# A change to a kernel

A Trainium2 kernel in raw Bass. Each change is traced through the code before it is run; then its result is given, and at the end why.

## The inputs

From the reference program:

~~~python
D_MODEL = 1024
BATCH = 1
SEQ = 256
DEPTH = 2
CHUNK = 64
N_META = 16
Q_BLOCK = 128
N_A = max(1, DEPTH // 2)
N_B = DEPTH - N_A
N_HEADS = 8
A_HEAD_DIM = D_MODEL // N_HEADS
A_KV_HEADS = 2
IDX_HEADS = 8
IDX_DIM = 64
TOPK_MAX = 256
A_Q = N_HEADS * A_HEAD_DIM
A_KV = A_KV_HEADS * A_HEAD_DIM
A_IDXQ = IDX_HEADS * IDX_DIM
A_SPLITS = [A_Q, A_Q + A_KV, A_Q + 2 * A_KV, A_Q + 2 * A_KV + A_IDXQ,
            A_Q + 2 * A_KV + A_IDXQ + IDX_DIM]
A_IN = A_Q + 2 * A_KV + A_IDXQ + IDX_DIM + IDX_HEADS
B_HEAD_DIM = D_MODEL // (2 * N_HEADS)
B_V_DIM = 2 * B_HEAD_DIM
B_Q = 2 * N_HEADS * B_HEAD_DIM
B_KV = 2 * N_HEADS * B_HEAD_DIM + N_HEADS * B_V_DIM
REL_BUCKETS = 32
REL_MAX_DIST = 128
D_FF = 2816
CONV_W = 3
EPS = 1e-6
NEG_INF = -1e30
FAR_CHUNK = 1 << 30
N_A_2 = DEPTH // 2
N_B_2 = DEPTH - N_A_2
GMLP_BLOCK = 128
GATE_DIM = 2 * D_MODEL
A_GROUPS = 8
A_GROUP_DIM = GATE_DIM // A_GROUPS
B_HEADS = 8
QK_NOPE = 128
QK_ROPE = 64
V_HEAD = 128
Q_LORA = 384
KV_LORA = 256
def setup_inputs(seed=0):
    out = dict(first_inputs(seed))
    for name, value in second_inputs(seed + 1).items():
        if name != "x":
            out[name + "_2"] = value
    return out
def setup_inputs(seed=0):
    import zlib
    import numpy as np
    out = dict(_drawn_inputs(seed))
    spreads = {}
    factors = {'qn_a': 3.452,
     'kn_a': 3.548,
     'lam_q1': 8.0,
     'conv_b': 4.437,
     'a_ln_v_g_2': 6.651,
     'a_ln_v_b_2': 8.0,
     'b_q_norm_g_2': 8.0,
     'kv_src_norm_g_2': 5.405,
     'kv_a_norm_g_2': 4.799}
    for name, (base, spread) in spreads.items():
        noise = np.random.default_rng([zlib.crc32(name.encode()), seed]).standard_normal(out[name].shape)
        drawn = base * np.exp(spread * noise) if base else spread * noise
        out[name] = __import__('jax').numpy.asarray(drawn.astype(out[name].dtype))
    for name, factor in factors.items():
        out[name] = (out[name] * factor).astype(out[name].dtype)
    return out
~~~

## The kernel

This version passes the check below. Parts that the changes do not touch are left out, as marked.

~~~python
import numpy as np
import concourse.bass as bass
from concourse import mybir
from contextlib import ExitStack
F32 = mybir.dt.float32
F32R = mybir.dt.float32r
I32 = mybir.dt.int32
ALU = mybir.AluOpType
ACT = mybir.ActivationFunctionType
AX = mybir.AxisListType
P = 128
D = 1024
DT = D // P
META = 16
T = META + 256
TOK = {"A": (META, META + P), "B": (META + P, T), "M": (0, META)}
TT = {"A": 0, "B": 1, "M": 2}
# ... lines 18 to 21 left out
UPT = 2 * FT
# ... lines 23 to 28 left out
EPS = 1e-6
NEG = -1e30
TAKEN = -3e38
R = 4
LR = 3
# ... lines 34 to 46 left out
C_ID, C_SWAP, C_INV, C_HS, C_SIGN = 0, 128, 256, 257, 259
# ... lines 48 to 62 left out
ST = {s.name: s for s in STAGES}
# ... lines 64 to 75 left out
SPLITS = {"in": 0, "up0": 8, "kvb": 16, "qb": 24, "up1": 32, "gv": 40, "gu": 40, "mlp0": 48,
# ... lines 77 to 86 left out
def build(nc, x, meta, table, w_in_a, w_o_a, w_kv_b, w_q_b, w_o_b, w_up, w_down, a_w_in, a_w_s,
          a_b_s, a_w_out, b_w_q_a, b_w_q_b, b_w_o, kv_w_a, kv_w_b, mlp_w1, mlp_w2, positions,
          vecs, lams, consts, onehot, out):
    with ExitStack() as ctx:
        def sb(name, shape, dt=F32):
            return ctx.enter_context(nc.sbuf_tensor(name, shape, dt))
        def sem(name):
            return ctx.enter_context(nc.semaphore(name))
# ... lines 95 to 102 left out
        vbuf = sb("vbuf", [P, 5248])
        skew = sb("skew", [P, 3200])
# ... lines 105 to 107 left out
        ones = sb("ones", [P, P])
        neg_half = sb("neg_half", [P, 48])
        acc, sq_t = sb("acc", [P, T]), sb("sq_t", [P, T])
        rb = sb("rb", [P, T])
        small = sb("small", [P, 390])
        bank = [ctx.enter_context(nc.psum_tensor(f"bank{i}", [P, 512], F32)) for i in range(8)]
        stream, misc = bank[:4], bank[4:]
# ... lines 115 to 117 left out
        ident = cst[:, C_ID:C_ID + P]
# ... lines 119 to 121 left out
        sk = skew[:, 0:8 * T].rearrange("p (h x) -> p h x", h=8)
# ... lines 123 to 125 left out
        aoh, aol = wide(wide_h, 2176, 8, T), wide(wide_l, 2176, 8, T)
# ... lines 127 to 136 left out
        def rcol(inst, tt, what=None):
            return (rn_all if what is None else what)[:, 3 * inst + tt:3 * inst + tt + 1]
        fq_a = cols(48)
        fk_a = cols(48)
        mx, nm, sm, ri = cols(4 * 8), cols(4 * 8), cols(4 * 8), cols(4 * 8)
        osq, of = cols(24), cols(24)
        gqk = cols(2)
        gsub = cols(1)
        lnst = cols(8)
        S = {k: sem(k) for k in (
            "x_loaded consts_loaded params_loaded table_loaded lam_loaded rel_stored skew_loaded "
            "params2_loaded pos_loaded hi_ready lo_ready block_done tile_read x_turned "
            "x_hi x_lo squares stat_sums mean_sq rnorm rb_sums rb_ready "
            "dve_step pool_step setup_dve rel_sums lam_prod lam_sums lam_exp lam_ready "
            "out_turned out_copied out_stored").split()}
        raw_loaded = [sem(f"raw_loaded{i}") for i in range(R)]
        steps = {"dve": 0, "pool": 0}
        def done(eng, ins, which):
            steps[which] += 1
            ins.then_inc(S[which + "_step"], 1)
            eng.wait_ge(S[which + "_step"], steps[which])
# ... lines 158 to 239 left out
        vn_b = vbuf[:, 2176:5248].rearrange("p (t c) -> p t c", t=3)
        on_b = vbuf[:, 0:2048].rearrange("p (t h c) -> p t h c", t=2, h=8)
# ... lines 242 to 246 left out
        on_meta, sq_meta = (qk_flat[:, 1024 * k:1024 * (k + 1)]
                            .rearrange("p (h c) -> p h c", h=8) for k in range(2))
# ... lines 249 to 255 left out
        lg = scr[:, 0:1632].rearrange("p (r m t) -> p r m t", r=LR, m=2)
        pt = scr[:, 1632:2400].rearrange("p (r b c) -> p r b c", r=2, b=3)
# ... lines 258 to 266 left out
        meta_col = cols(16)
# ... lines 268 to 275 left out
        (wi_turned, idx_relu, rel_read, idx_sc, a_sq, a_ssq, v_turned, fk_ready, v_read, fk_spread,
         kn_ready, b_sq, b_ssq, vb_read, vb_turned, fkb_ready, kb_ready, fkb_spread, ob_scaled,
         ob_hi, ob_lo, ob_turned, ob_fac, ws_turned, ws_ready, ws_summed, v_normed, sv_read, sv_done,
         gp_gelu, gp_prod, gp_hi, gp_lo, c_ssq, c_sqd, c_hi, c_lo, kp_copied, swapped, fkv_ready,
         fkv_spread, rotated, hg_ready, fk_sum, fq_sum, ln_var, ln_rstd, rot_ang, rot_sin, q_padded,
# ... lines 281 to 286 stand in the diff
        def fac(buf, r, tt):
            return buf[:, 3 * r + tt:3 * r + tt + 1]
        def facs(buf, r0, n, tt):
            return buf[:, 3 * r0 + tt:3 * (r0 + n - 1) + tt + 1:3]
        att_sems = [sem("att_" + k) for k in (
            "products logits exps probs turned copied outputs out_hi out_lo "
            "meta_products meta_logits meta_exps meta_probs meta_turned meta_copied meta_outputs "
            "meta_out_hi meta_out_lo meta_even meta_read").split()]
# ... lines 295 to 301 stand in the diff
                 self.mo0, self.mo, self.meven, self.mread) = att_sems
            def keys(self, qt):
                lo = META if self.name == "c" else 0
                return lo, TOK[qt][1]
# ... lines 306 to 308 left out
        def half_heads(att, buf, r0, tt=None):
            v = buf[:, 0:24 * att.maps].rearrange("p (m x) -> p m x", m=att.maps)
            if tt is None:
                return v[:, :, 3 * r0:3 * (r0 + 4)]
            return v[:, :, 3 * r0 + tt:3 * (r0 + 3) + tt + 1:3]
        def half_columns(att, n):
            return neg_half[:, 0:att.maps * n].rearrange("p (m x) -> p m x", m=att.maps)
        att_a, att_b, att_c = Att("a", 1, 0, 0, 1), Att("b", 2, 16, 1, 5),\
            Att("c", 1, 32, 2, 8)
# ... lines 318 to 326 stand in the diff
        INDEX = {6: [0, 1], 7: [2, 3, 4], 8: [5, 6, 7], 9: [8, 9], 10: [10, 11], 11: [12, 13],
                 12: [14, 15]}
        def INDEX_BANK(n):
            return misc[n % 3] if n < 8 else misc[n % 2]
# ... lines 331 to 346 stand in the diff
                if peel:
# ... lines 348 to 357 left out
        def _(sp):
# ... lines 359 to 382 left out
        def _(pe):
# ... lines 384 to 415 left out
            def from_x(s, t0=0):
                base = SPLITS[s.name]
                def ready(k):
                    pe.wait_ge(S["x_lo"], base + k + 1)
# ... lines 420 to 427 left out
            def from_heads(att, t0=0):
# ... lines 429 to 434 stand in the diff
            def stat_sums(inst, t0):
# ... lines 436 to 465 left out
            def logits(att, q_of, u):
                hh, qt = att.units[u]
                lo, hi = att.keys(qt)
# ... lines 469 to 478 stand in the diff
                    for x_, (qv, kv) in enumerate(pairs):
                        ins = pe.matmul(LG_BANK[u % 2][0][:, lo:hi],
                                        qv[:, TOK[qt][0]:TOK[qt][1]], kv[:, lo:hi],
                                        start=x_ == 0,
                                        stop=x_ == len(pairs) - 1 and att.name != "a")
                    if att.name == "a":
                        pe.wait_ge(keep_ready, TT[qt] + 1)
                        ins = pe.matmul(LG_BANK[u % 2][0][:, lo:hi], ident_r,
                                        keep[:, TT[qt], lo:hi], start=False, stop=True)
                ins.then_inc(att.qk, 1)
            def keep_warm(dst, n):
                for _ in range(n):
                    pe.matmul(dst[:, 0:T], xh[:, 0, 0:P], xh[:, 1, :], start=True, stop=True)
# ... lines 492 to 502 stand in the diff
                hh, qt = att.units[v]
# ... lines 504 to 510 stand in the diff
                    ins = pe.matmul(dst, a, c, start=x_ == 0, stop=x_ == len(bls) - 1)
                ins.then_inc(att.pv, 1)
            def attention(att, q_of, v_of, after_first=None):
# ... lines 514 to 521 left out
                for u in range(n + 1):
# ... lines 523 to 528 left out
                    if u == 11 and own_meta:
                        meta_outputs(att, v_of)
                    if u >= 1:
# ... lines 532 to 566 stand in the diff
                        for hh in range(e, H, 2):
                            qv, kv = q_of(hh, m)[0]
# ... lines 569 to 571 left out
                    if e == 0:
                        ins.then_inc(att.meven, 1)
                        pe.wait_ge(att.meven, att.meta + 1)
                ins.then_inc(att.mq, 1)
            def meta_turn(att):
                pe.wait_ge(att.mp, att.meta + 1)
                for hh in range(H):
                    ins = pe.transpose(META_TP[att.name][0:META, META * hh:META * (hh + 1)],
# ... lines 580 to 610 stand in the diff
                    pe.transpose(bk[:, P * x_:P * (x_ + 1)], ident, ident)
# ... lines 612 to 770 left out
            def qk_padded(u, m):
                hh = att_b.units[u][0]
# ... lines 773 to 780 stand in the diff
            s = ST["gv"]
# ... lines 782 to 936 left out
        SECOND = {"kvb": ("ln_attn_g", 8, {g: [g] for g in range(8)}, 24),
                  "kva": ("norm_mix_g", 8, {0: [0, 1, 2, 3], 1: [4, 5, 6, 7]}, 64)}
        @block.scalar
        def _(act):
# ... lines 941 to 962 left out
            def second(s, g):
                name, off, by, base = SECOND[s.name]
                for c in by.get(g, []):
                    act.wait_ge(S["tile_read"], s.t0)
                    act.activation(xbh[:, c, :], h[:, c, :], ACT.Copy,
                                   scale=vcol(name, None, 0, off + c)).then_inc(S["x_hi"], 1)
            def exps(att, u):
                hh, qt = att.units[u]
                lo, hi = att.keys(qt)
                act.wait_ge(att.l, att.base + u + 1)
                for m in range(att.maps):
                    k = 2 * (u % 16) + m
                    ins = act.activation(lg[:, u % LR, m, lo:hi], lg[:, u % LR, m, lo:hi],
                                         ACT.Exp, bias=nm[:, k:k + 1], scale=-1.0,
                                         accum_out=sm[:, k:k + 1])
                ins.then_inc(att.e, 1)
            def turned(att, v):
                nb = len(att.blocks(att.units[v][1]))
# ... lines 981 to 987 stand in the diff
                for m in range(att.maps):
# ... lines 989 to 991 left out
            def meta_turned(att):
                act.wait_ge(att.mt, att.meta + 1)
                act.activation(pt_m[0:META, :, :],
                               META_TP[att.name][0:META, 0:P].rearrange("p (h t) -> p h t", h=8),
                               ACT.Copy).then_inc(att.mpt, 1)
            def attention(att):
                n = len(att.units)
                own_meta = att.name != "c"
                for u in range(-2, n + 1):
# ... lines 1001 to 1008 left out
                    if u == 12 and own_meta:
                        act.wait_ge(att.mpv, att.meta + 1)
                        act.activation(aoh[:, :, 0:META],
                                       META_LG["a"][0][:, 0:P].rearrange("p (h t) -> p h t", h=8),
                                       ACT.Copy).then_inc(att.mo0, 1)
                    if u >= 2 and u % 2 == 0:
# ... lines 1015 to 1017 left out
                        act.wait_ge(att.pv, att.base + u)
                        act.activation(aoh[:, hh:hh + 2, lo:hi],
# ... lines 1020 to 1049 stand in the diff
            act.dma_start(table_sb[0:32, :], table).then_inc(S["table_loaded"], 16)
            act.dma_start(lam_sb[0:64, :], lams).then_inc(S["lam_loaded"], 16)
# ... lines 1052 to 1054 left out
            for c in range(DT):
                act.wait_ge(S["x_turned"], c + 1)
                act.activation(xh[:, c, :], X_BANK[c][:, 0:T], ACT.Copy,
                               scale=vcol("ln_attn_g", None, 0, c)).then_inc(S["x_hi"], 1)
# ... lines 1059 to 1138 left out
            def kvb_after(s, i, g):
                second(s, g)
                if g < 8:
                    read(s, i, g)
                    if g >= 4:
                        act.wait_ge(b_ssq, g - 3)
# ... lines 1145 to 1147 left out
            def qb_after(s, i, g):
                read(s, i, g)
                act.wait_ge(b_ssq, 8 + g - 3)
                act.activation(u_ring[:, g % 4, :], qk[:, QB_ORDER[g], :], ACT.Square)\
# ... lines 1152 to 1163 stand in the diff
            def gv_after(s, i, g):
                act.wait_ge(S["block_done"], s.n0 + 4 * (g + 1))
                act.wait_ge(S["rnorm"], 5)
                for q in range(2):
                    act.activation(vv[:, q, 512 * g:512 * (g + 1)],
                                   stream[(s.t0 + 2 * g + q) % R][:, :], ACT.Gelu,
                                   scale=rcol(4, q)).then_inc(S["tile_read"], 1)
            stage("gv", gv_after)
            def high_product(c):
                act.wait_ge(gp_prod, c + 1)
                act.activation(wide_h[:, 256 * c:256 * (c + 1)], c_ring[:, c % 4, META:T],
                               ACT.Copy).then_inc(gp_hi, 1)
# ... lines 1176 to 1249 left out
        def _(pool):
            def rsqrt(buf_out, buf_in, n, wait, value, sig):
                pool.wait_ge(wait, value)
                pool.tensor_tensor(buf_out, buf_in, neg_half[:, 0:n], ALU.pow).then_inc(sig, 1)
# ... lines 1254 to 1286 left out
                    pool.tensor_copy(high, gated).then_inc(ffn["hi"], 1)
# ... lines 1288 to 1308 left out
            def tile_factors(att, k):
                f = half_heads(att, fq_a, 4, TT["MAB"[k]])
                pool.wait_ge(fq_sum, att.fq + k + 1)
                pool.tensor_tensor(f, f, half_columns(att, 4), ALU.pow).then_inc(fq_ready, 1)
                pool.wait_ge(fq_ready, att.fq + k + 1)
# ... lines 1314 to 1323 left out
            def masked_bias(qt, half):
# ... lines 1325 to 1331 left out
                pool.tensor_tensor(dst, sk[:, 4 * half:4 * half + 4, o:o + hi],
                                   g.to_broadcast([P, 4, hi]), ALU.mult).then_inc(bias_ready, 1)
            def pad_queries(u):
                hh, qt = att_b.units[u]
                e = 64 * (hh % 2)
                pool.wait_ge(S["tile_read"], ST["qb"].t0 + min(2 * (hh // 2) + 2, 8))
                if u >= 2:
                    pool.wait_ge(att_b.qk, att_b.base + u - 1)
                for m in range(2):
                    ins = pool.tensor_copy(q_pad[e:e + 64, u % 2, m, :],
# ... lines 1342 to 1351 stand in the diff
            pool.dma_start(rel_rows.rearrange("(h x) -> h x", h=8), rel_sb[0:8, :])\
# ... lines 1353 to 1365 left out
            pool.wait_ge(fq_sum, att_a.fq)
# ... lines 1367 to 1372 left out
            masked_bias("B", 0)
            masked_bias("B", 1)
# ... lines 1375 to 1392 stand in the diff
            token_squares("down1", META)
# ... lines 1394 to 1417 left out
        def _(dve):
# ... lines 1419 to 1484 left out
            def second(s, g):
                name, off, by, base = SECOND[s.name]
                for c in by.get(g, []):
                    dve.wait_ge(S["x_hi"], base + c + 1)
                    dve.scalar_tensor_tensor(xbl[:, c, :], h[:, c, :],
                                             vcol(name, None, 0, off + c),
                                             xbh[:, c, :].bitcast(F32),
                                             ALU.mult, ALU.subtract).then_inc(S["x_lo"], 1)
            def softmax_scores(att, u, score_of):
                hh, qt = att.units[u]
                lo, hi = att.keys(qt)
                dve.wait_ge(att.qk, att.base + u + 1)
# ... lines 1497 to 1503 stand in the diff
                dve.wait_ge(att.e, att.base + v + 1)
                done(dve, dve.reciprocal(ri[:, k:k + att.maps], sm[:, k:k + att.maps]), "dve")
                return k
            def softmax_norm(att, v):
# ... lines 1508 to 1510 left out
                p0 = lg[:, v % LR, 0, lo:hi]
                dve.tensor_scalar(p0, p0, ri[:, k:k + 1], None, ALU.mult).then_inc(att.p, 1)
# ... lines 1513 to 1521 stand in the diff
                                         ALU.mult, ALU.add).then_inc(att.p, 1)
            def attention(att, score_of, beside):
                n = len(att.units)
                own_meta = att.name != "c"
                for u in range(n + 4):
                    if own_meta and u in (4, 8):
                        dve.wait_ge(fq_ready, att.fq + 1 + u // 4)
# ... lines 1529 to 1537 left out
                    if u >= 5 and u % 2 == 1:
# ... lines 1539 to 1541 left out
                        dve.wait_ge(att.oh, att.ob + w + 1)
                        dve.tensor_tensor(aol[:, hh:hh + 2, lo:hi],
                                          PV_BANK[w % 2][:, 0:2 * P]
# ... lines 1545 to 1564 stand in the diff
                dve.wait_ge(fq_ready, att.fq + 1)
                lms = [lg_m[0:META, m, :, :] for m in range(att.maps)]
# ... lines 1567 to 1571 left out
                ins.then_inc(att.mread, 1)
                dve.wait_ge(att.mread, att.meta + 1)
# ... lines 1574 to 1664 left out
            def query_sums(att, half):
                for tt in "MAB":
                    f = half_heads(att, fq_a, 4 * half, TT[tt])
                    ins = dve.tensor_scalar(f, half_heads(att, misc[2 + half], 4 * half, TT[tt]),
                                            e_scaled[:, TT[tt]:TT[tt] + 1], None, ALU.add)
                    if half == 1 or tt == "B":
                        ins.then_inc(fq_sum, 1)
# ... lines 1672 to 1808 left out
            up(0)
# ... lines 1810 to 1815 stand in the diff
                                            misc[g % 2][0:n, P * TT[tt]:P * TT[tt] + P],
# ... lines 1817 to 1837 left out
            def qb_after(s, i, g):
# ... lines 1839 to 1846 left out
                if g == 5:
                    dve.wait_ge(b_ssq, 12)
                    query_sums(att_b, 0)
                for j in KEY_TILES.get(g, []):
                    key_b(j)
# ... lines 1852 to 1917 stand in the diff
            def gv_after(s, i, g):
# ... lines 1919 to 2129 left out
    two = lambda v: np.concatenate([v.reshape(-1), v.reshape(-1)])
# ... lines 2131 to 2143 left out
    arrays.update(vecs=vecs, lams=lams, consts=consts, onehot=onehot)
# ... lines 2145 to 2158 left out
~~~

## The check

Each version is built for the chip and then run in the instruction-level simulator with its race detector on. The run must end, and the outputs must be finite and agree with the reference within bounds. A version can fail by a data race, a semaphore race, a deadlock, NaN or inf, wrong values, a read of memory that it has not written, or a refusal by the build. The simulator fills memory that was never written with NaN and refuses most reads of bytes that still belong to an earlier tile. The race detector takes semaphore waits and drains, with what follows from them, as order. Queue order serves between TensorE's matmuls and transposes, except in the row-tile case below; on another engine it does not order a compute instruction's write after an earlier compute instruction's read, whatever the distance. It also counts as data races, when nothing orders them, two engines on one PSUM bank and 32-partition quadrant, reads included; two matmuls from different row tiles of one tiling mode into one bank and quadrant; and two Pool instructions in which different Q7 cores both read or both write the same 16 partitions, the cores being counted from each operand's start partition. A wait on an engine's compute instruction covers its earlier compute instructions. Most reads of SBUF or PSUM bytes last written under another tensor's name are refused, padding included.

## Change 1, to the kernel above

~~~diff
--- before.py
+++ after.py
@@ -281,6 +281,11 @@
          idx_used, ob_sum, skew_masked) = [sem(k) for k in names]
         fq_ready, half_added = sem("fq_ready"), sem("half_added")
         x_kept, x_squared = sem("x_kept"), sem("x_squared")
+        bias_b_ready, inv_b_ready, vb_zeroed = [sem(k) for k in
+                                                "bias_b_ready inv_b_ready vb_zeroed".split()]
+        om_squared, om_summed, om_mean, om_fac, om_spread, om_copied, om_scaled, om_hi = [
+            sem(k) for k in ("om_squared om_summed om_mean om_fac om_spread om_copied om_scaled "
+                             "om_hi").split()]
         keep_ready, bias_ready, fq_negated, roots_ready = [sem(k) for k in "keep_ready bias_ready fq_negated roots_ready".split()]
         ffn = {k: sem(f"ffn_{k}") for k in ("cin", "ca", "cd", "silu", "gated", "hi", "lo")}
         mlp = {k: sem(f"mlp_{k}") for k in ("hi", "sq", "lo")}
@@ -295,7 +300,8 @@
         class Att:
             def __init__(self, name, maps, base, meta, fq):
                 self.name, self.maps, self.base, self.meta, self.fq = name, maps, base, meta, fq
-                self.ob = {"a": 0, "b": 8, "c": 24}[name]
+                self.ob = {"a": 0, "b": 8, "c": 16}[name]
+                self.lows = {"a": 0, "b": 8, "c": 8}[name]
                 self.units = [(hh, qt) for qt in "AB" for hh in range(H)]
                 (self.qk, self.l, self.e, self.p, self.t, self.pt, self.pv, self.oh,
                  self.ol, self.mq, self.ml, self.me, self.mp, self.mt, self.mpt, self.mpv,
@@ -318,9 +324,9 @@
         ssq_bank = misc[2]
         def att_done(eng, att):
             if att.name == "b":
-                eng.wait_ge(ob_lo, 5)
+                eng.wait_ge(ob_lo, 4)
             else:
-                eng.wait_ge(att.ol, att.ob + 8)
+                eng.wait_ge(att.ol, att.lows + 8)
             if att.name == "a":
                 eng.wait_ge(att.mo, att.meta + 1)
         SKEW_IN = 16 * P // SHIFTS
@@ -331,16 +337,30 @@
         KEY_TILES = {2: [0], 3: [1], 4: [2, 3], 5: [4, 5], 6: [6, 7]}
         ROTARY_TILES = {1: [0, 1], 2: [2, 3]}
         FIRST_BLOCKS = {1: 0, 3: 1, 7: 2}
-        TURNED_B = [("A", 0, 4, stream[2]), ("A", 4, 4, stream[3]), ("M", 0, 8, misc[2]),
-                    ("B", 0, 4, misc[0]), ("B", 4, 4, misc[1])]
+        OUT_GROUPS = [("A", 0, 4), ("A", 4, 4), ("B", 0, 4), ("B", 4, 2), ("B", 6, 2)]
+        LOWS_DONE = [1, 2, 3, 5, 6]
+        META_LOW_DONE = 4
+        TURNS_B = list(range(10)) + ["g0", 10, 11, 12, 13, "g1", 14, 15, "g2", "g3", "g4"]
+        bias_b = [[skew[:, 2176:2448], skew[:, 2448:2720]], [skew[:, 2720:2992], acc[:, :]]]
+        squares_junk, inv_b = skew[:, 2992:3120], skew[:, 3120:3168]
+        meta_sq, meta_fac = sq_t[:, 0:P], sq_t[:, P:2 * P]
+        meta_out = vbuf[:, 2048:2176]
         LG_BANK = [[misc[0], misc[1]], [stream[2], stream[3]]]
         X_BANK = stream + misc
         TP_BANK = [misc[2], misc[3]]
         PV_BANK = [stream[0], stream[1]]
-        META_LG = {"a": [misc[1]], "b": [stream[0], stream[1]]}
-        META_TP = {"a": stream[3], "b": stream[1]}
+        META_LG = {"a": [misc[1]], "b": [stream[2], stream[3]]}
+        META_TP = {"a": stream[3], "b": stream[2]}
+        META_OUT, META_SUM = misc[0], misc[1]
         bias_a = {"A": vbuf[:, 0:8 * 144].rearrange("p (h x) -> p h x", h=8),
                   "B": vbuf[:, 2944:2944 + 8 * T].rearrange("p (h x) -> p h x", h=8)}
+        def turn_bank_b(item):
+            return TP_BANK[TURNS_B.index(item) % 2]
+        def scores_bank_b(u, m):
+            qt = att_b.units[u][1]
+            if qt == "A":
+                return misc[u % 2][:, 144 * m:144 * (m + 1)]
+            return LG_BANK[u % 2][m][:, 0:T]
         def sweep(eng, s, group, peel=None, straight=False):
             peel = s.peel if peel is None else peel
             if s.loop and not straight:
@@ -429,6 +449,8 @@
                 def ready(k):
                     if k == 0:
                         att_done(pe, att)
+                    if att.name == "b" and k in (4, 6):
+                        pe.wait_ge(ob_lo, 3 + k // 2)
                 both = (lambda k: ao[:, :, k, t0:T]) if att.name == "c" else None
                 return dict(mh=lambda k: aoh[:, k, t0:T], ml=lambda k: aol[:, k, t0:T], t0=t0,
                             ready=ready, nk=DT, both=both)
@@ -469,10 +491,14 @@
                 if u >= 2:
                     pe.wait_ge(att.l, att.base + u - 1)
                 if att.name == "b":
+                    if u == 8:
+                        pe.wait_ge(att.l, att.base + 8)
+                    if u == 9:
+                        pe.wait_ge(att.mpt, att.meta + 1)
                     pe.wait_ge(q_padded, u + 1)
                     for m in range(2):
                         qv, kv = qk_padded(u, m)
-                        ins = pe.matmul(LG_BANK[u % 2][m][:, lo:hi], qv, kv[:, lo:hi],
+                        ins = pe.matmul(scores_bank_b(u, m), qv, kv[:, lo:hi],
                                         start=True, stop=True)
                 else:
                     pairs = q_of(hh, 0)
@@ -492,11 +518,15 @@
             def turn_probs(att, v):
                 hh, qt = att.units[v]
                 pe.wait_ge(att.p, att.base + v + 1)
-                if v >= 2:
+                bank_ = TP_BANK[v % 2]
+                if att.name == "b":
+                    bank_ = turn_bank_b(v)
+                    turn_free_b(v)
+                elif v >= 2:
                     pe.wait_ge(att.pt, att.base + v - 1)
                 for x_, bl in enumerate(att.blocks(qt)):
                     lo, hi = TOK[bl]
-                    dst = TP_BANK[v % 2][0:hi - lo, P * x_:P * (x_ + 1)]
+                    dst = bank_[0:hi - lo, P * x_:P * (x_ + 1)]
                     ins = pe.transpose(dst, lg[:, v % LR, 0, lo:hi], ident)
                 ins.then_inc(att.t, 1)
             def outputs(att, v_of, v, dst):
@@ -504,7 +534,7 @@
                 pe.wait_ge(att.pt, att.base + v + 1)
                 bls = att.blocks(qt)
                 for x_, bl in enumerate(bls):
-                    rows = P if att.name == "a" else TOK[bl][1] - TOK[bl][0]
+                    rows = TOK[bl][1] - TOK[bl][0] if att.name == "c" else P
                     prob = pt[0:rows, v % 2, x_, :]
                     val = v_of(hh, bl)[0:rows, :]
                     a, c = (prob, val) if att.name == "b" else (val, prob)
@@ -532,35 +562,64 @@
                         v = u - 1
                         if v >= 4 and v % 2 == 0:
                             pe.wait_ge(att.oh, att.ob + v // 2 - 1)
-                            pe.wait_ge(att.ol, att.ob + v // 2 - 1)
+                            pe.wait_ge(att.ol, att.lows + v // 2 - 1)
                         outputs(att, v_of, v, PV_BANK[v // 2 % 2][:, P * (v % 2):P * (v % 2 + 1)])
+            def turn_free_b(item):
+                i = TURNS_B.index(item)
+                if i < 2:
+                    return
+                before = TURNS_B[i - 2]
+                if isinstance(before, int):
+                    pe.wait_ge(att_b.pt, att_b.base + before + 1)
+                else:
+                    pe.wait_ge(ob_lo, LOWS_DONE[int(before[1])])
+            def turn_outputs_b(n):
+                tt, h0, heads = OUT_GROUPS[n]
+                item = f"g{n}"
+                pe.wait_ge(ob_scaled, n + 1)
+                turn_free_b(item)
+                for k in range(heads):
+                    ins = pe.transpose(turn_bank_b(item)[:, P * k:P * (k + 1)],
+                                       on_b[:, TT[tt], h0 + k, :], ident)
+                ins.then_inc(ob_turned, 1)
+            def meta_sums_b():
+                pe.wait_ge(om_squared, 1)
+                pe.matmul(META_SUM[:, 0:1], meta_sq, ones[:, 0:1], start=True, stop=True)\
+                    .then_inc(om_summed, 1)
+            def meta_spread_b():
+                pe.wait_ge(om_fac, 1)
+                pe.matmul(META_SUM[:, P:2 * P], meta_col[:, 1:2].to_broadcast([P, P]), ident,
+                          start=True, stop=True).then_inc(om_spread, 1)
             def attention_b(att, q_of, v_of, after_first):
                 n = len(att.units)
                 logits(att, q_of, 0)
                 after_first()
                 meta_logits(att, q_of)
-                for u in range(n + 2):
-                    if u + 1 < n:
-                        logits(att, q_of, u + 1)
+                keep_warm(stream[0], 12)
+                logits(att, q_of, 1)
+                for u in range(n + 1):
+                    if u + 2 < n:
+                        logits(att, q_of, u + 2)
+                    if u < n:
+                        turn_probs(att, u)
+                    if u == 5:
+                        meta_turn(att)
+                    if u == 9:
+                        turn_outputs_b(0)
+                    if u == 13:
+                        turn_outputs_b(1)
                     if u == n:
                         meta_outputs(att, v_of)
-                    if 1 <= u <= n:
-                        turn_probs(att, u - 1)
-                    if u == 3:
-                        meta_turn(att)
-                    if u == n + 1:
-                        turn_b(0)
-                        turn_b(1)
-                    if u >= 2:
-                        v = u - 2
-                        if v == 0:
-                            pe.wait_ge(att.mread, att.meta + 1)
-                        if v == 1:
-                            pe.wait_ge(att.mpt, att.meta + 1)
-                        if v >= 2:
-                            pe.wait_ge(att.oh, att.ob + v - 1)
-                            pe.wait_ge(att.ol, att.ob + v - 1)
-                        outputs(att, v_of, v, PV_BANK[v % 2][:, 0:P])
+                    if u >= 1:
+                        v = u - 1
+                        if v >= 4 and v % 2 == 0:
+                            pe.wait_ge(att.oh, att.ob + v // 2 - 1)
+                        outputs(att, v_of, v, PV_BANK[v // 2 % 2][:, P * (v % 2):P * (v % 2 + 1)])
+                turn_outputs_b(2)
+                meta_sums_b()
+                turn_outputs_b(3)
+                meta_spread_b()
+                turn_outputs_b(4)
             def meta_logits(att, q_of):
                 for e in range(2):
                     for m in range(att.maps):
@@ -580,31 +639,16 @@
                                        lg_m[0:META, 0, hh, :], ident[0:META, 0:META])
                 ins.then_inc(att.mt, 1)
             def meta_outputs(att, v_of):
+                dst = META_LG["a"][0]
                 if att.name == "b":
+                    dst = META_OUT
                     pe.wait_ge(att.l, att.base + 15)
                 pe.wait_ge(att.mpt, att.meta + 1)
                 for hh in range(H):
                     prob, val = pt_m[0:META, hh, :], v_of(hh, "M")[0:META, :]
-                    if att.name == "b":
-                        dst = LG_BANK[0][hh // 4][0:META, P * (hh % 4):P * (hh % 4 + 1)]
-                        ins = pe.matmul(dst, prob, val, start=True, stop=True)
-                    else:
-                        ins = pe.matmul(META_LG["a"][0][:, META * hh:META * (hh + 1)], val, prob,
-                                        start=True, stop=True)
+                    ins = pe.matmul(dst[:, META * hh:META * (hh + 1)], val, prob,
+                                    start=True, stop=True)
                 ins.then_inc(att.mpv, 1)
-            def turn_b(n):
-                tt, h0, heads, bk = TURNED_B[n]
-                pe.wait_ge(ob_scaled, n + 1)
-                if n == 0:
-                    pe.wait_ge(att_b.l, att_b.base + 16)
-                for k in range(heads):
-                    if tt == "M":
-                        ins = pe.transpose(bk[:, META * k:META * (k + 1)], on_meta[0:META, k, :],
-                                           ident[0:META, 0:META])
-                    else:
-                        ins = pe.transpose(bk[:, P * k:P * (k + 1)], on_b[:, TT[tt], h0 + k, :],
-                                           ident)
-                ins.then_inc(ob_turned, 1)
             pe.wait_ge(S["consts_loaded"], 16)
             for bk in TP_BANK:
                 for x_ in range(1, 3):
@@ -773,8 +817,6 @@
                 return q_pad[:, u % 2, m, :], qk[:, 8 + 4 * m + hh // 2, :]
             v_b = lambda hh, bl: vn_b[:, TT[bl], P * hh:P * (hh + 1)]
             attention_b(att_b, qk_b, v_b, last_squares_b)
-            for n in range(2, 5):
-                turn_b(n)
             simple("wo_b", lambda s: from_heads(att_b))
             up("up1", 0, CONV_IN[1])
             down("down1", CONV_OUT[1], FT, T, ffn["lo"], FT)
@@ -981,7 +1023,8 @@
                 act.wait_ge(att.t, att.base + v + 1)
                 if v >= 2:
                     act.wait_ge(att.pv, att.base + v - 1)
-                act.activation(pt[:, v % 2, 0:nb, :], TP_BANK[v % 2][:, 0:P * nb],
+                bank_ = turn_bank_b(v) if att.name == "b" else TP_BANK[v % 2]
+                act.activation(pt[:, v % 2, 0:nb, :], bank_[:, 0:P * nb],
                                ACT.Copy).then_inc(att.pt, 1)
             def meta_exps(att):
                 act.wait_ge(att.ml, att.meta + 1)
@@ -1020,30 +1063,62 @@
                                        PV_BANK[w % 2][:, 0:2 * P]
                                        .rearrange("p (h t) -> p h t", h=2),
                                        ACT.Copy).then_inc(att.oh, 1)
+            def pair_out_b(w):
+                att = att_b
+                hh, qt = att.units[2 * w]
+                act.wait_ge(att.pv, att.base + 2 * w + 2)
+                act.activation(on_b[:, TT[qt], hh:hh + 2, :],
+                               PV_BANK[w % 2][:, 0:2 * P].rearrange("p (h t) -> p h t", h=2),
+                               ACT.Copy).then_inc(att.oh, 1)
+            def scale_out_b(n):
+                tt, h0, heads = OUT_GROUPS[n]
+                act.wait_ge(ob_fac, n + 1)
+                for hh in range(h0, h0 + heads):
+                    ins = act.activation(on_b[:, TT[tt], hh, :], on_b[:, TT[tt], hh, :], ACT.Copy,
+                                         scale=fac(of, hh, TT[tt]))
+                ins.then_inc(ob_scaled, 1)
+            def high_out_b(n):
+                tt, h0, heads = OUT_GROUPS[n]
+                lo, hi = TOK[tt]
+                act.wait_ge(ob_turned, n + 1)
+                act.activation(aoh[:, h0:h0 + heads, lo:hi],
+                               turn_bank_b(f"g{n}")[:, 0:heads * P]
+                               .rearrange("p (h t) -> p h t", h=heads),
+                               ACT.Copy, scale=gsub).then_inc(ob_hi, 1)
             def attention_b(att):
                 n = len(att.units)
-                for u in range(n + 3):
-                    if u >= 3:
-                        v = u - 3
-                        hh, qt = att.units[v]
-                        act.wait_ge(att.pv, att.base + v + 1)
-                        k = 3 * hh + TT[qt]
-                        if v >= 1:
-                            act.wait_ge(att.oh, att.ob + v)
-                        act.activation(acc[:, 0:P], PV_BANK[v % 2][:, 0:P], ACT.Square,
-                                       scale=ri[:, 2 * v:2 * v + 1],
-                                       accum_out=osq[:, k:k + 1]).then_inc(att.oh, 1)
-                        act.activation(on_b[:, TT[qt], hh, :], PV_BANK[v % 2][:, 0:P],
-                                       ACT.Copy, scale=ri[:, 2 * v:2 * v + 1])\
-                           .then_inc(att.ol, 1)
-                    if u < n:
-                        exps(att, u)
-                    if 1 <= u <= n:
-                        turned(att, u - 1)
-                    if u == 1:
+                for u in range(-2, n + 1):
+                    if 0 <= u < n:
+                        turned(att, u)
+                    if u + 2 < n:
+                        exps(att, u + 2)
+                    if u == 2:
                         meta_exps(att)
-                    if u == 3:
+                    if u == 6:
                         meta_turned(att)
+                    if u >= 2 and u % 2 == 0:
+                        pair_out_b(u // 2 - 1)
+                    if u == 8:
+                        scale_out_b(0)
+                    if u == 10:
+                        high_out_b(0)
+                    if u == 12:
+                        scale_out_b(1)
+                    if u == 14:
+                        high_out_b(1)
+                scale_out_b(2)
+                act.wait_ge(att.mpv, att.meta + 1)
+                act.activation(meta_sq, META_OUT[:, 0:P], ACT.Square).then_inc(om_squared, 1)
+                high_out_b(2)
+                scale_out_b(3)
+                high_out_b(3)
+                act.wait_ge(om_spread, 1)
+                act.activation(meta_fac, META_SUM[:, P:2 * P], ACT.Copy).then_inc(om_copied, 1)
+                scale_out_b(4)
+                act.wait_ge(om_scaled, 1)
+                act.activation(aoh[:, :, 0:META], meta_out.rearrange("p (h t) -> p h t", h=8),
+                               ACT.Copy).then_inc(om_hi, 1)
+                high_out_b(4)
             act.dma_start(cst[:, :], consts).then_inc(S["consts_loaded"], 16)
             act.dma_start(vec[:, :], vecs).then_inc(S["params_loaded"], 16)
             act.dma_start(onehot_sb[0:32, :], onehot).then_inc(S["table_loaded"], 16)
@@ -1152,12 +1227,6 @@
                    .then_inc(b_sq, 1)
             stage("qb", qb_after)
             attention_b(att_b)
-            for n, (tt, h0, heads, bk) in enumerate(TURNED_B):
-                lo, hi = TOK[tt]
-                act.wait_ge(ob_turned, n + 1)
-                act.activation(aoh[:, h0:h0 + heads, lo:hi],
-                               bk[:, 0:heads * (hi - lo)].rearrange("p (h t) -> p h t", h=heads),
-                               ACT.Copy, scale=gsub).then_inc(ob_hi, 1)
             stage("wo_b", residual)
             up(1)
             stage("down1", residual)
@@ -1342,10 +1411,23 @@
                                            qk[e:e + 64, 4 * m + hh // 2, slice(*TOK[qt])])
                 ins.then_inc(q_padded, 1)
                 pool.wait_ge(q_padded, u + 1)
-            def output_factors(k):
-                f = facs(of, 0, 8, TT["AMB"[k]])
-                rsqrt(f, f, 8, ob_sum, k + 1, ob_fac)
-                pool.wait_ge(ob_fac, k + 1)
+            def output_factors(n):
+                tt, h0, heads = OUT_GROUPS[n]
+                f = facs(of, h0, heads, TT[tt])
+                rsqrt(f, f, heads, ob_sum, n + 1, ob_fac)
+                pool.wait_ge(ob_fac, n + 1)
+            def scaled_bias(u):
+                hh, qt = att_b.units[u]
+                lo, hi = att_b.keys(qt)
+                o = P if qt == "A" else 0
+                pool.wait_ge(inv_b_ready, 1 if hh < 4 else 2 if qt == "A" else 3)
+                if u >= 2:
+                    pool.wait_ge(att_b.l, att_b.base + u - 1)
+                for m in range(2):
+                    ins = pool.tensor_scalar(bias_b[u % 2][m][:, 0:hi], sk[:, hh, o:o + hi],
+                                             fac(inv_b, 8 * m + hh, TT[qt]), None, ALU.mult)
+                ins.then_inc(bias_b_ready, 1)
+                pool.wait_ge(bias_b_ready, u + 1)
             pool.memset(q_pad[:, :, :, :], 0.0)
             done(pool, pool.memset(mx[:, 0:12], 0.5), "pool")
             pool.wait_ge(rel_read, 1)
@@ -1375,18 +1457,24 @@
             token_squares("wo_a", 0)
             norm(1, 0)
             up(0)
+            pool.memset(vn_b[:, 2, :], 0.0).then_inc(vb_zeroed, 1)
             token_squares("down0", 0)
             norm(2, 0)
             rsqrt(fk_a[:, 0:48], fk_a[:, 0:48], 48, fk_sum, 2, fkb_ready)
             first_factors(att_b)
             for u in range(16):
-                if u in (2, 3, 4):
-                    tile_factors(att_b, u - 2)
-                if u == 15:
+                pad_queries(u)
+                scaled_bias(u)
+                if u in (0, 1, 2):
+                    tile_factors(att_b, u)
+                if u == 8:
                     output_factors(0)
-                pad_queries(u)
-            output_factors(1)
+                if u == 12:
+                    output_factors(1)
             output_factors(2)
+            rsqrt(meta_col[:, 1:2], meta_col[:, 0:1], 1, om_mean, 1, om_fac)
+            output_factors(3)
+            output_factors(4)
             token_squares("wo_b", 0)
             norm(3, 0)
             up(1)
@@ -1497,7 +1585,9 @@
                 if u >= LR:
                     dve.wait_ge(att.t, att.base + u - LR + 1)
                 k = 2 * (u % 16)
-                score_of(hh, qt, LG_BANK[u % 2], lg[:, u % LR, :, lo:hi], nm[:, k:k + att.maps],
+                banks = (LG_BANK[u % 2] if att.name != "b"
+                         else [scores_bank_b(u, m) for m in range(2)])
+                score_of(hh, qt, banks, lg[:, u % LR, :, lo:hi], nm[:, k:k + att.maps],
                          lo, hi).then_inc(att.l, 1)
             def inverse_sums(att, v):
                 k = 2 * (v % 16)
@@ -1513,9 +1603,11 @@
             def softmax_mix(att, v):
                 hh, qt = att.units[v]
                 lo, hi = att.keys(qt)
-                k = inverse_sums(att, v)
+                k = 2 * (v % 16)
+                dve.wait_ge(att.e, att.base + v + 1)
                 p0 = lg[:, v % LR, 0, lo:hi]
                 w2 = mx[:, k + 1:k + 2]
+                done(dve, dve.reciprocal(ri[:, k + 1:k + 2], sm[:, k + 1:k + 2]), "dve")
                 done(dve, dve.scalar_tensor_tensor(w2, ri[:, k + 1:k + 2], lam_neg, sm[:, k:k + 1],
                                                    ALU.mult, ALU.mult), "dve")
                 dve.scalar_tensor_tensor(p0, lg[:, v % LR, 1, lo:hi], w2, p0,
@@ -1545,20 +1637,84 @@
                                           .rearrange("p (h t) -> p h t", h=2),
                                           aoh[:, hh:hh + 2, lo:hi].bitcast(F32), ALU.subtract)\
                            .then_inc(att.ol, 1)
-            def attention_b(att, score_of, beside):
+            def squares_b(w):
+                att = att_b
+                hh, qt = att.units[2 * w]
+                dve.wait_ge(att.oh, att.ob + w + 1)
+                for k in range(2):
+                    o = on_b[:, TT[qt], hh + k, :]
+                    ins = dve.tensor_tensor_reduce(out=squares_junk, in0=o, in1=o, scale=1.0,
+                                                   scalar=0.0, op0=ALU.mult, op1=ALU.add,
+                                                   accum_out=fac(osq, hh + k, TT[qt]))
+                    done(dve, ins, "dve")
+            def output_sums(n):
+                tt, h0, heads = OUT_GROUPS[n]
+                v0 = h0 + (8 if tt == "B" else 0)
+                f, sums = facs(of, h0, heads, TT[tt]), sm[:, 2 * v0:2 * (v0 + heads) - 1:2]
+                done(dve, dve.scalar_tensor_tensor(f, sums, EPS, sums, ALU.mult, ALU.mult), "dve")
+                dve.scalar_tensor_tensor(f, facs(osq, h0, heads, TT[tt]), 1.0 / 128, f,
+                                         ALU.mult, ALU.add).then_inc(ob_sum, 1)
+            def output_low(n):
+                tt, h0, heads = OUT_GROUPS[n]
+                lo, hi = TOK[tt]
+                dve.wait_ge(ob_hi, n + 1)
+                dve.scalar_tensor_tensor(aol[:, h0:h0 + heads, lo:hi],
+                                         turn_bank_b(f"g{n}")[:, 0:heads * P]
+                                         .rearrange("p (h t) -> p h t", h=heads),
+                                         gsub, aoh[:, h0:h0 + heads, lo:hi].bitcast(F32),
+                                         ALU.mult, ALU.subtract).then_inc(ob_lo, 1)
+            def inverse_b(half, tt):
+                if half == 0:
+                    dst, f = half_heads(att_b, inv_b, 0), half_heads(att_b, fq_a, 0)
+                else:
+                    dst, f = half_heads(att_b, inv_b, 4, TT[tt]), half_heads(att_b, fq_a, 4, TT[tt])
+                dve.reciprocal(dst, f).then_inc(inv_b_ready, 1)
+            def attention_b(att, score_of):
                 n = len(att.units)
-                for u in range(n + 3):
-                    if u in (4, 8):
-                        dve.wait_ge(fq_ready, att.fq + 1 + u // 4)
+                inverse_b(0, None)
+                for u in range(n + 1):
                     if u < n:
                         softmax_scores(att, u, score_of)
-                    if 1 <= u <= n:
+                    if u >= 1:
                         softmax_mix(att, u - 1)
-                    if u == 1:
+                    if u == 0:
+                        dve.wait_ge(b_ssq, 16)
+                        query_sums(att, 1)
+                    if u == 2:
+                        dve.wait_ge(fq_ready, att.fq + 2)
+                        inverse_b(1, "A")
                         meta_scores(att)
-                    if u == 2:
+                    if u == 5:
                         meta_probs(att)
-                    beside(u)
+                        dve.wait_ge(fq_ready, att.fq + 3)
+                        inverse_b(1, "B")
+                    if u >= 4 and u % 2 == 0:
+                        squares_b(u // 2 - 2)
+                    if u == 6:
+                        output_sums(0)
+                    if u == 10:
+                        output_sums(1)
+                    if u == 12:
+                        output_low(0)
+                    if u == 14:
+                        output_sums(2)
+                    if u == 16:
+                        output_sums(3)
+                        output_low(1)
+                squares_b(7)
+                output_sums(4)
+                dve.wait_ge(om_summed, 1)
+                dve.tensor_scalar(meta_col[:, 0:1], META_SUM[:, 0:1], 1.0 / 128, EPS, ALU.mult,
+                                  ALU.add).then_inc(om_mean, 1)
+                output_low(2)
+                dve.wait_ge(om_copied, 1)
+                dve.scalar_tensor_tensor(meta_out, META_OUT[:, 0:P], gsub, meta_fac, ALU.mult,
+                                         ALU.mult).then_inc(om_scaled, 1)
+                dve.wait_ge(om_hi, 1)
+                dve.tensor_tensor(aol[:, :, 0:META], meta_out.rearrange("p (h t) -> p h t", h=8),
+                                  aoh[:, :, 0:META].bitcast(F32), ALU.subtract).then_inc(ob_lo, 1)
+                output_low(3)
+                output_low(4)
             meta_shape = [META, H, META]
             def meta_scores(att):
                 dve.wait_ge(att.mq, att.meta + 1)
@@ -1810,6 +1966,8 @@
             stage("down0", residual(0))
             def value_b(g):
                 dve.wait_ge(vb_turned, g + 1)
+                if g == 0:
+                    dve.wait_ge(vb_zeroed, 1)
                 for tt in "ABM":
                     n = TOK[tt][1] - TOK[tt][0]
                     ins = dve.tensor_scalar(vn_b[0:n, TT[tt], P * g:P * (g + 1)],
@@ -1852,66 +2010,16 @@
             stage("qb", qb_after)
             dve.wait_ge(fq_ready, att_b.fq)
             def score_b(hh, qt, banks, dst, negated_top, lo, hi):
-                o = P if qt == "A" else 0
+                u = att_b.units.index((hh, qt))
+                dve.wait_ge(bias_b_ready, u + 1)
                 for m in range(2):
-                    ins = dve.scalar_tensor_tensor(dst[:, m, :], banks[m][:, lo:hi],
-                                                   fac(fq_a, 8 * m + hh, TT[qt]),
-                                                   sk[:, hh, lo + o:hi + o], ALU.mult, ALU.add)
-                done(dve, ins, "dve")
-                return dve.tensor_reduce(negated_top, dst, AX.X, ALU.min)
-            def output_sums(tt):
-                dve.tensor_scalar(facs(of, 0, 8, TT[tt]), facs(osq, 0, 8, TT[tt]), 1.0 / 128, EPS,
-                                  ALU.mult, ALU.add).then_inc(ob_sum, 1)
-            def output_scaled(n):
-                tt, h0, heads, _ = TURNED_B[n]
-                rows = META if tt == "M" else P
-                t_ = on_meta[0:META, :, :] if tt == "M" else on_b[:, TT[tt], h0:h0 + 4, :]
-                f = facs(of, h0, heads, TT[tt])[0:rows, :].unsqueeze(2)\
-                    .to_broadcast([rows, heads, P])
-                dve.tensor_tensor(t_, t_, f, ALU.mult).then_inc(ob_scaled, 1)
-            def outputs_b(u):
-                if u == 0:
-                    dve.wait_ge(b_ssq, 16)
-                    query_sums(att_b, 1)
-                if u == 12:
-                    dve.wait_ge(att_b.ol, att_b.ob + 8)
-                    output_sums("A")
-                if u in (14, 15):
-                    dve.wait_ge(ob_fac, 1)
-                    output_scaled(u - 14)
-                if u == len(att_b.units) + 1:
-                    dve.wait_ge(att_b.mpv, att_b.meta + 1)
-                    for k in range(2):
-                        ins = dve.tensor_copy(on_meta[0:META, 4 * k:4 * k + 4, :],
-                                              LG_BANK[0][k][0:META, :]
-                                              .rearrange("p (h c) -> p h c", h=4))
-                    done(dve, ins, "dve")
-                    done(dve, dve.tensor_tensor(sq_meta[0:META, :, :], on_meta[0:META, :, :],
-                                                on_meta[0:META, :, :], ALU.mult), "dve")
-                    done(dve, dve.tensor_reduce(osq[0:META, 2:24:3], sq_meta[0:META, :, :], AX.X,
-                                                ALU.add), "dve")
-                    output_sums("M")
-            attention_b(att_b, score_b, outputs_b)
-            dve.wait_ge(att_b.ol, att_b.ob + 16)
-            output_sums("B")
-            def output_low(n):
-                tt, h0, heads, bk = TURNED_B[n]
-                lo, hi = TOK[tt]
-                dve.wait_ge(ob_hi, n + 1)
-                dve.scalar_tensor_tensor(aol[:, h0:h0 + heads, lo:hi],
-                                         bk[:, 0:heads * (hi - lo)]
-                                         .rearrange("p (h t) -> p h t", h=heads),
-                                         gsub, aoh[:, h0:h0 + heads, lo:hi].bitcast(F32),
-                                         ALU.mult, ALU.subtract).then_inc(ob_lo, 1)
-            dve.wait_ge(ob_fac, 2)
-            output_scaled(2)
-            output_low(0)
-            output_low(1)
-            dve.wait_ge(ob_fac, 3)
-            output_scaled(3)
-            output_scaled(4)
-            for n in range(2, 5):
-                output_low(n)
+                    ins = dve.tensor_tensor_reduce(out=dst[:, m, :], in0=banks[m],
+                                                   in1=bias_b[u % 2][m][:, 0:hi],
+                                                   scale=fac(fq_a, 8 * m + hh, TT[qt]), scalar=3e38,
+                                                   op0=ALU.add, op1=ALU.min,
+                                                   accum_out=negated_top[:, m:m + 1])
+                return ins
+            attention_b(att_b, score_b)
             stage("wo_b", residual(0))
             up(1)
             stage("down1", residual(META))
~~~

### Trace

1. Hunks, in order.
 - New semaphores: `bias_b_ready`, `inv_b_ready`, `vb_zeroed`, `om_*`.
 - `Att`: `ob` for c becomes 16, and `lows` is added. `att_done` now takes `ob_lo` 4 for b.
 - New tables: `OUT_GROUPS`, `LOWS_DONE`, `TURNS_B`. New SBUF views lie in `skew`, `acc`, `sq_t` and `vbuf`. b's meta banks become stream[2], stream[3], misc[0] and misc[1].
 - PE: extra `ready` waits, score banks, turn order, 128-row outputs, `keep_warm`, meta path.
 - ACT: pair copies, scaling, highs. Pool: value memset, scaled bias, factors. DVE: fused scores, squares, sums, lows, inverses.

2. Counts. a makes 8 `oh` increments. b now makes one per pair, also 8, so c starts at 16, as `"c": 16` says. b no longer increments `ol`; hence `lows` is 8 for c. `ob_lo` rises in DVE order low0, low1, low2, meta, low3, low4 = 1, 2, 3, 4, 5, 6. This matches `LOWS_DONE = [1, 2, 3, 5, 6]`. At 4, heads 0-3 are complete, as are A and M for heads 4-7. `3 + k // 2` gives 5 before head 4 and 6 before head 6. The counts agree.

3. Score banks. A units hold both maps in `misc[u % 2]`, columns 0:144 and 144:288 of 512. The second `start=True` clears bits only, and neither map accumulates. Units 0 to 7 alternate misc[0] and misc[1]. Unit 8 needs both, and `att.base + 8` shows unit 7 read. Unit 9 needs stream[2] and stream[3]; `mpt` shows the meta transpose in stream[2] read, and through `mp` and `mread` the meta logits too. Unit 10 waits for `l` 9, so unit 8 is read. No bank conflict here.

4. Could `keep_warm(stream[0], 12)` or the moved meta logits meet a qb reader of the stream banks? They follow `after_first()`. The body of `last_squares_b` is left out; its squares come from `qk` after `read(s, i, g)`, and `query_sums(att, 1)` waits for `b_ssq` 16. Nothing printed contradicts an order. `query_sums` half 1 reads misc[3], and turn 1 writes misc[3] only after `p` 2, later on the DVE.

5. Turn order. PE issues 0..9, g0, 10..13, g1, 14, 15, g2, g3, g4, exactly the list. g0 has index 10 and goes to misc[2]. Turn 11 has index 12 and waits for `ob_lo` 1. Turn 15 has index 17, behind g1 at 15, and waits for 2. g4 at 20 follows g2 and waits for 3. Each low comes after its high, so ACT has finished with the bank too.

6. Deadlock at g0? DVE u=6 runs `squares_b(1)`, which needs `oh` 2 relative. ACT gives that at u=4 after `pv` 4, from PE u=4. `output_sums(0)` then feeds Pool after unit 8's bias, and ACT scales at u=8. That ACT trip first runs `exps(10)`, which needs `l` 11, so `logits(10)`, issued at PE u=8. PE reaches g0 at u=9 with everything behind it already issued. Turn 11 needs low0, at DVE u=12 after mix 11. Its high is at ACT u=10, behind `exps(12)`, which needs scores 12, also DVE u=12 but earlier. No cycle.

7. Later trips. PE u=13 waits for `ob_scaled` 2. ACT u=12 needs `exps(14)`, so scores 14, whose logits were issued at PE u=12; Pool's factor 1 needs `ob_sum` 2 from DVE u=10. Turn 15 needs low1 at DVE u=16, whose high at ACT u=14 needs g1 and outputs 13, both before PE u=15. `logits(9)` at PE u=7 waits for `mpt` at ACT u=6, behind `exps(8)`, whose logits are from PE u=6. These all proceed.

8. The tail. PE issues g2, meta sums, g3, spread, g4. ACT issues scale2, meta square, high2, scale3, high3, copy, scale4, meta high, high4. DVE issues sums 4, mean, low2, meta product, meta low, low3, low4. Pool issues factor 2, meta root, factors 3 and 4. `om_summed` needs `om_squared`, which is ahead of high2. g3 needs factor 3, behind the meta root, which needs only `om_mean`. g4 needs low2, ahead of the DVE's `om_copied` wait. The chain ends. misc[1] is rewritten for the spread only after `om_fac`, hence after the DVE read.

9. Pool and DVE at the start. `inverse_b(0, None)` precedes unit 0, and `scaled_bias(0)` waits for 1. Unit 4 on Pool needs `inv_b_ready` 2 from DVE u=2, which needs tile factor A from Pool u=1; its sums come from DVE u=0. The B inverses at DVE u=5 need Pool u=2. Reuse of a bias slot waits for `l` of unit u-2. Any DVE masking of `sk` precedes the `inv_b_ready` increment.

10. Values. Old scores were bank*f + sk; new ones are (bank + sk/f)*f, with minimum from 3e38, finite in fp32. A masked 1e30 divided by an ordinary f stays finite. The pair copies on ACT now leave out 1/s0: on' = s0*on. The factor becomes (sum/128 + EPS*s0²)^-0.5, the same normalised result. `sums` takes columns 2*v0, stride 2, where map 0's sums sit.

11. Value padding. `rows` is P for b, so the M block multiplies rows 16-127 of `pt`. These are leftovers of a TP bank that begins with identity transposes, so they are written and, as far as the printed lines go, finite. `vn_b[:, 2, :]` is vbuf 4224:5248, all zeroed by Pool. `value_b` waits for `vb_zeroed` before filling rows 0-15. The zero product closes this.

12. Meta path. `val` as stationary gives [c, (h,t)], so the ones matmul sums over c into 128 partitions. Broadcast column times identity yields col[j] on every row, as `meta_fac` needs. `meta_out` is vbuf 2048:2176, between `on_b` and `vn_b`.

13. New storage. `skew[:, 2176:3168]` fits in 3200 and lies past `sk`. Other uses of it, and of `acc` and `sq_t` at this time, stand in left-out lines. `tensor_tensor_reduce` has one PSUM input, which the Trainium skill permits on VectorE; whether the builder takes a pointer `scale` the Trainium skill does not say.

14. Weighing. No certain fault was met. The riskiest new accesses are the aliased bias buffers, closed among printed lines by the `l` wait, and the TP bank reuse, closed by `turn_free_b`. The forecast is a pass, with some doubt left for the fused reduce and hidden aliases.

Verdict before the run: it passes the check (chance of passing: 73 in 100).

### Result

The version passed the check. It also gave the right result on a Trainium2 chip.

## Why change 1 passed

A near version failed with a data race:

~~~text
RaceCondition: Serialization hazard (Pool instruction with Q7 core 4 reading SBUF partitions 64-79 then Pool instruction with Q7 core 0 reading SBUF partitions 64-79): the earlier instruction is Pool instruction #152 and engine Pool is only synchronized with Pool instructions through #150 when the current instruction issues; two Q7 cores both reading, or both writing, the same 16 SBUF partitions at the same time can corrupt data and hang the Pool engine (seen on trn2 hardware). Make the Pool engine wait for the earlier instruction's completion before it issues the current one.
Earlier instruction:
[cut]
~~~

From that version to this one:

~~~diff
--- before.py
+++ after.py
@@ -603,5 +603,5 @@
                     if u < n:
                         turn_probs(att, u)
-                    if u == 4:
+                    if u == 5:
                         meta_turn(att)
                     if u == 9:
@@ -1095,5 +1095,5 @@
                     if u == 2:
                         meta_exps(att)
-                    if u == 4:
+                    if u == 6:
                         meta_turned(att)
                     if u >= 2 and u % 2 == 0:
@@ -1416,4 +1416,5 @@
                 f = facs(of, h0, heads, TT[tt])
                 rsqrt(f, f, heads, ob_sum, n + 1, ob_fac)
+                pool.wait_ge(ob_fac, n + 1)
             def scaled_bias(u):
                 hh, qt = att_b.units[u]
@@ -1427,4 +1428,5 @@
                                              fac(inv_b, 8 * m + hh, TT[qt]), None, ALU.mult)
                 ins.then_inc(bias_b_ready, 1)
+                pool.wait_ge(bias_b_ready, u + 1)
             pool.memset(q_pad[:, :, :, :], 0.0)
             done(pool, pool.memset(mx[:, 0:12], 0.5), "pool")
@@ -1683,7 +1685,6 @@
                         inverse_b(1, "A")
                         meta_scores(att)
-                    if u == 3:
+                    if u == 5:
                         meta_probs(att)
-                    if u == 5:
                         dve.wait_ge(fq_ready, att.fq + 3)
                         inverse_b(1, "B")
~~~

The easiest break was between neighbouring Pool instructions. `scaled_bias(u)` reads `sk[:, hh, ...]` on all 128 partitions, so Q7 core 4 handles partitions 64-79. `pad_queries(u+1)` for an odd head has `e = 64 * (hh % 2)` = 64. Cores are counted from the operand's start, so core 0 reads 64-79 there. Queue order does not hold core 0 back: the message states the rule for two readers, and the Trainium skill says consecutive Pool instructions are no barrier between cores.

`pool.wait_ge(bias_b_ready, u + 1)` closes it here, because the increment sits on the second `tensor_scalar` and covers the first. The near version lacked that line. Its message, #152 with Pool synchronized only through #150, fits the two `tensor_scalar` instructions after a waited pair of `tensor_copy`. The pair is likely `scaled_bias` then `pad_queries`, since the message names neither.

`pool.wait_ge(ob_fac, n + 1)`, also absent there, serves the same rule after units 8 and 12, where the next units, 9 and 13, have odd heads. Removing either line alone was not run. In the opposite direction, `pool.wait_ge(q_padded, u + 1)` already stood in `pad_queries`. The kernel before the change already waited on `ob_fac` in `output_factors` and had no `scaled_bias`.

The trace in hindsight. Steps 5 to 8, on bank turns and the wait chains, recount correctly and carry much of the pass. Step 9 is the gap: it follows Pool's producers and slot reuse but not which Q7 cores read partitions 64-79, so the two closing waits go unnamed, and step 14 ranks other accesses as riskiest. Step 4 rests on the left-out `last_squares_b`. Step 9's "Any DVE masking of `sk`", step 11's finite leftovers and step 13's aliases also lean on unprinted lines. The result settles, for the build and the tested run, step 13's doubt about a pointer `scale` and those about hidden aliases.

To carry over. When a change puts a full-partition Pool instruction beside one whose operand starts at partition 64, count the Q7 cores from each operand's start and look for a Pool wait on the earlier instruction's completion before the later one, even when both only read.
